# A change to a kernel

A Trainium2 kernel in raw Bass. Each change is traced through the code before it is run; then its result is given, and at the end why.

## The inputs

From the reference program:

~~~python
D_MODEL = 1024
BATCH = 1
SEQ = 512
DEPTH = 1
CTX_LEN = 256
GRID_W = 64
A_CHUNK = 2 * GRID_W
A_WIDTH = D_MODEL
A_GROUPS = 8
A_GROUP_DIM = A_WIDTH // A_GROUPS
GLA_HEADS = 4
GLA_DK = D_MODEL // 2
GLA_DV = D_MODEL
GLA_HEAD_K = GLA_DK // GLA_HEADS
GLA_HEAD_V = GLA_DV // GLA_HEADS
GLA_GATE_RANK = 16
GLA_TAU = 16.0
GLA_CHUNK = 64
N_EXPERTS = 16
N_EXPERT_GROUPS = 4
EXPERTS_PER_GROUP = N_EXPERTS // N_EXPERT_GROUPS
TOP_K = 2
D_EXPERT = 3 * D_MODEL // 2
MOE_BLOCK = 128
EPS = 1e-6
IN_SIZES = (2 * A_WIDTH, GLA_DK, GLA_DK, GLA_DV, GLA_DV, GLA_GATE_RANK, GLA_GATE_RANK, 2 * D_MODEL)
IN_COLS = sum(IN_SIZES)
DEPTH_2 = 2
N_MIXERS = 2
S5_GROUP = 16
S5_GROUPS = D_MODEL // S5_GROUP
S5_STATE = 64
N_HEADS = 16
HEAD_DIM = D_MODEL // N_HEADS
IDX_HEADS = 8
IDX_DIM = 64
TOPK_MAX = 256
Q_BLOCK = 128
ROPE_THETA = 10000.0
D_FF = ((8 * D_MODEL // 3 + 255) // 256) * 256
N_S5 = (DEPTH_2 + 1) // 2
N_DSA = DEPTH_2 // 2
_drawn_inputs = setup_inputs
def setup_inputs(seed=0):
    out = dict(first_inputs(seed))
    for name, value in second_inputs(seed + 1).items():
        if name != "x":
            out[name + "_2"] = value
    return out
def setup_inputs(seed=0):
    import zlib
    import numpy as np
    out = dict(_drawn_inputs(seed))
    spreads = {}
    factors = {'g_norm1': 4.681,
     'g_norm2': 2.763,
     'gla_norm_g': 8.0,
     'sgu_ln_g': 4.347,
     'sgu_ln_b': 8.0,
     'sgu_b': 8.0,
     'b_branch': 8.0,
     'g_final': 3.181,
     's5_lambda_re_2': 8.0,
     'dsa_q_norm_2': 8.0,
     'dsa_k_norm_2': 8.0,
     'norm_mix_2': 2.796}
    for name, (base, spread) in spreads.items():
        noise = np.random.default_rng([zlib.crc32(name.encode()), seed]).standard_normal(out[name].shape)
        drawn = base * np.exp(spread * noise) if base else spread * noise
        out[name] = jnp.asarray(drawn.astype(out[name].dtype))
    for name, factor in factors.items():
        out[name] = (out[name] * factor).astype(out[name].dtype)
    return out
~~~

## The kernel

This version passes the check below. Parts that the changes do not touch are left out, as marked.

~~~python
from contextlib import ExitStack
import numpy as np
import concourse.bass as bass
from concourse import mybir
F32 = mybir.dt.float32
F32R = mybir.dt.float32r
I32 = mybir.dt.int32
U32 = mybir.dt.uint32
ALU = mybir.AluOpType
ACT = mybir.ActivationFunctionType
AX = mybir.AxisListType
P = 128
D = 1024
KT = D // P
T = 512
TC = 256
TA = T + TC
NTX, NTC = T // P, TC // P
EPS = 1e-6
HEADS, HK, HV = 4, 128, 256
RANK = 16
GC = 64
NE, NG, EG = 16, 4, 4
FE = 1536
FET = FE // P
BLK = 128
NBLK = 2 * T // BLK + NE
FF = 2816
FFT = FF // P
S5G, S5H, S5P, S5T = 64, 16, 64, 8
S5C = T // S5T
AH, HD = 16, 64
IH = 8
TOPK = 128
# ... lines 35 to 38 left out
KF = 1024
COLS = {}
_at = 0
for _name, _n in (("b_mod", 48), ("g_norm1", 8), ("g_norm2", 8), ("gla_g", 8), ("b_branch", 16),
                  ("g_final", 8), ("b_gate2", 8), ("s5_d", 8), ("norm_mix", 16), ("norm_ffn", 16),
                  ("c", 16), ("qk_gain", 2)):
# ... lines 45 to 51 left out
def unit_table(stream, depth):
    at, table = 0, {}
# ... lines 54 to 70 left out
JOBS_A = ["ssx", "ssc"] + [f"modrow{n}" for n in range(4)] + ["mod1", "lrx", "lrc"]
JOBS_A += [f"k{s}{h}" for h in range(HEADS) for s in "xc"] + ["mod2"]
JOBS_A += [f"la{s}{d}{h}" for d in range(2) for h in range(HEADS) for s in "xc"]
# ... lines 74 to 96 stand in the diff
JOBS_A += ["ss2", "route"] + [f"tok{t}{n}" for t in range(NTX) for n in range(2)] + ["rank"]
JA = {name: n for n, name in enumerate(JOBS_A)}
assert len(JA) == len(JOBS_A)
# ... lines 100 to 139 left out
    return dict(xbuf=dram("xbuf", (NBLK + 1) * BLK, D), ybuf=dram("ybuf", NBLK * BLK, D),
                ud=dram("ud", S5G, S5H, S5T, S5C), kd=dram("kd", S5G, S5H, 2 * S5T, S5H),
                yd=dram("yd", S5G, S5H, S5T, S5C))
# ... lines 143 to 165 left out
    half = np.pi / 2
# ... lines 167 to 183 left out
    chunk, order = [-1, False], phase["order"]
# ... lines 185 to 192 left out
        slot, at = reach(key, n)
        return slot[:, at, :]
    def wide(key, n):
        slot, at = reach(key, n)
        return slot[:, at:at + 4, :].rearrange("p a b -> p (a b)")
    def mm(o, lhsT, rhs, start, stop):
        ins = pe.matmul(o, lhsT, rhs, start=start, stop=stop)
# ... lines 200 to 203 left out
    def opened(name):
        n = jobs[name]
        assert n == order[0], name
        order[0] += 1
        if n >= 8:
            pe.wait_ge(phase["bank_free"][n % 8], n // 8)
        return psum[n % 8]
    def by_columns(name, key, rhs, n, m=P, depth=KT):
        ps = opened(name)
        for kt in range(depth):
            ins = mm(ps[0:m, 0:n], unit(key, kt)[:, 0:m], rhs(kt), kt == 0, kt == depth - 1)
        ins.then_inc(phase["bank_done"], 1)
# ... lines 216 to 226 left out
    parts, jobs, order, half = phase["parts"], phase["jobs"], phase["order"], [-1, False]
# ... lines 228 to 235 left out
        ins = pe.matmul(o, lhsT, rhs, start=start, stop=stop)
# ... lines 237 to 240 left out
    def opened(name):
        n = jobs[name]
        assert n == order[0], name
        order[0] += 1
        pe.wait_ge(phase["bank_free"][n % 8], n // 8)
        return psum[n % 8]
    def by_columns(name, key, moving, depth=KT, split_before=None):
        ps = opened(name)
        for kt in range(depth):
            (whigh, wlow), at = reach(key, kt)
            if split_before is not None:
                pe.wait_ge(phase["split_ready"], split_before + kt + 1)
            high, low = moving(kt)
            mm(ps[:], wlow[:, at, :], high, kt == 0, False)
            mm(ps[:], whigh[:, at, :], high, False, False)
            ins = mm(ps[:], whigh[:, at, :], low, False, kt == depth - 1)
        ins.then_inc(phase["bank_done"], 1)
# ... lines 258 to 270 left out
def block_kernel(nc, io, out, scratch):
    with ExitStack() as ctx:
# ... lines 273 to 294 left out
        psum = [ctx.enter_context(nc.psum_tensor(f"bank{b}", [P, 512], F32)) for b in range(8)]
        def page(first, *shape):
            n = int(np.prod(shape))
            of, base = (ring_pages, 0) if first < RING_PAGES else (arena, RING_PAGES)
            at = int((first - base) * KF)
            view = of[:, at:at + n]
            names = "abcde"[:len(shape)]
            if len(shape) == 1:
                return view
            return view.rearrange(f"p ({' '.join(names)}) -> p {' '.join(names)}",
                                  **{k: v for k, v in zip(names[1:], shape[1:])})
        ident = sb("ident", [P, P])
        ones = sb("ones", [P, P])
        tri = sb("tri", [P, P])
        gmask = sb("gmask", [P, 2, P], U32)
# ... lines 310 to 314 left out
        eps = sb("eps", [P, 1])
        blast = sb("blast", [P, 2, 48])
        decay = sb("decay", [P, 2, 48])
# ... lines 318 to 324 left out
        best1, best2, gscore, before = (sb(n, [P, NTX * NG]) for n in ("best1", "best2", "gscore", "before"))
# ... lines 326 to 331 left out
        brow = sb("brow", [1, NE])
        wiw = sb("wiw", [P, KT, IH])
# ... lines 334 to 337 left out
        def col(name, j=0):
            return cols[:, COLS[name][0] + j:COLS[name][0] + j + 1]
# ... lines 340 to 346 left out
        vv = page(23, NTX + NTC, D)
        la = [page(29, HEADS, TA), page(32, HEADS, TA)]
        qin = [page(35, HEADS, T), qq]
        kin = [page(37, HEADS, T), kk[:, :, 0:T]]
# ... lines 351 to 353 left out
        lr = page(46, TA)
# ... lines 355 to 368 stand in the diff
        sgb, sga = page(26, KT, T), page(43, KT, T)
# ... lines 370 to 381 left out
        bank_done = sem("bank_done")
        bank_free = [sem(f"bank_free_{b}") for b in range(8)]
        s_const, s_cols, s_x, s_ctx, s_late = (sem(n) for n in ("s_const", "s_cols", "s_x", "s_ctx", "s_late"))
# ... lines 385 to 399 stand in the diff
            eng.wait_ge(bank_done, JOBS[name] + 1)
            return psum[JOBS[name] % 8]
        def free(name):
            return bank_free[JOBS[name] % 8]
# ... lines 404 to 452 left out
        st = page(42, 2, T)
# ... lines 454 to 459 left out
        qT, kT = page(16, KT, T), page(20, KT, T)
# ... lines 461 to 464 left out
        bias = [page(32, T), page(43, T)]
# ... lines 466 to 472 left out
        oT = page(38, KT, T)
# ... lines 474 to 484 left out
        RS = rs_b
# ... lines 486 to 527 left out
        def copied(eng, ins, done, count, name):
            ins.then_inc(done, 1)
            eng.wait_ge(done, count)
            eng.sem_inc(free(name), 1)
        block = ctx.enter_context(nc.Block())
        @block.sync
        def _(sp):
# ... lines 535 to 566 left out
            for c in range(CHUNKS_A, CHUNKS_A + CHUNKS_B):
                if c == CHUNKS_A + RING_A:
# ... lines 569 to 580 left out
                    for s in range(S5T):
                        lo = (1 + s) * S5H
                        sp.dma_start(mflat[16 * s:16 * s + 16], kflat[:, :, lo:lo + P]).then_inc(mt_in, 16)
# ... lines 584 to 589 left out
        @block.gpsimd
# ... lines 591 to 598 stand in the diff
                    pool.wait_ge(S["mod_used"], c - RING_M + 1)
                pool.dma_start(ring_m[c % RING_M], io["mod2"][c]).then_inc(mod_in[c % RING_M], 16)
            pool.wait_ge(bank_done, JA["ssx"] + 1)
            nc.gpsimd.memset(zero, 0.0).then_inc(pool_step, 1)
            pool.wait_ge(pool_step, 1)
            spread = zero.unsqueeze(1).to_broadcast([P, 4, D // 4])
# ... lines 605 to 615 stand in the diff
                steps[0] += 1
                ins.then_inc(pool_step, 1)
                pool.wait_ge(pool_step, steps[0])
            pool.wait_ge(bank_done, JA["wb7"] + 1)
            pool.dma_start(phase[:], io["s5_phase"]).then_inc(S["b_s5_in"], 16)
            pool.dma_start(sp5[:, 0:3, :], io["s5_lam"]).then_inc(S["b_s5_in"], 16)
# ... lines 622 to 628 stand in the diff
                for t in range(NTX):
                    pool.indirect_dma_start(scratch["xbuf"],
# ... lines 631 to 676 left out
        def _(pe):
            unit, wide, mm, opened, by_columns, by_rows = products(pe, psum, phase_a)
# ... lines 679 to 686 left out
            for n in range(4):
                ps = opened(f"modrow{n}")
# ... lines 689 to 695 stand in the diff
                ins = pe.transpose(ps[:, 2 * b:2 * b + 2], modrow[0:2, b // 4, (b % 4) * P:(b % 4 + 1) * P],
                                   ident[0:2, 0:2])
            ins.then_inc(bank_done, 1)
            hx = lambda kt: h1[:, kt, 0:T]
# ... lines 700 to 718 left out
            for h in range(HEADS):
                by_columns(f"q{h}", ("q", h), hx, T)
# ... lines 721 to 791 stand in the diff
                    ins = pe.matmul(ps[:, t * P:(t + 1) * P], zv[:, t, j * P:(j + 1) * P], wsp[:, j, :],
                                    start=True, stop=True)
                ins.then_inc(bank_done, 1)
            pe.wait_ge(S["ob_ready"], KT)
# ... lines 796 to 1040 left out
        def _(act):
            steps = [0]
            def link(ins):
                steps[0] += 1
                ins.then_inc(act_step, 1)
                act.wait_ge(act_step, steps[0])
# ... lines 1047 to 1064 left out
            for kt in range(KT):
                for s, (a, b) in enumerate(((0, T), (T, TA))):
                    nc.scalar.activation(h1[:, kt, a:b], h1[:, kt, a:b], ACT.Identity, bias=modc[:, kt, s:s + 1],
                                         scale=scale1[:, kt, s:s + 1]).then_inc(S["h1_ready"], 1)
# ... lines 1069 to 1077 left out
            for d in range(2):
                act.wait_ge(S["z_ready"], d + 1)
                zf = la[d].rearrange("p a b -> p (a b)")
# ... lines 1081 to 1086 left out
                if d == 0:
                    for h in range(HEADS):
                        ps = result(act, f"q{h}")
                        nc.scalar.activation(qq[:, h, :], ps[:], ACT.Copy, scale=float(HK) ** -0.5) \
                            .then_inc(free(f"q{h}"), 1)
                nc.scalar.activation(ebx, la[d][:, :, 0:T], ACT.Exp, scale=1.0 / 16).then_inc(S["eb_full"], 1)
                act.wait_ge(S["eb_used"], 2 * d + 1)
                nc.scalar.activation(ebx, la[d][:, :, 0:T], ACT.Exp, scale=-1.0 / 16).then_inc(S["eb_full"], 1)
                act.wait_ge(S["kexp_in"], d + 1)
                nc.scalar.activation(zf, zf, ACT.Exp, scale=1.0 / 16).then_inc(S["kexp_out"], 1)
            n_v = 0
            for n in range(2):
                for t in range(NTX + NTC):
                    ps = result(act, f"v{n}{t}")
                    nc.scalar.activation(vv[:, t, n * 512:(n + 1) * 512], ps[:], ACT.Copy).then_inc(S["v_ready"], 1)
# ... lines 1102 to 1136 stand in the diff
                    act.wait_ge(S["ob_ready"], j - 1)
                nc.scalar.activation(rtmp[:, j % 2, :], ps[:], ACT.Silu).then_inc(S["silu_r"], 1)
                act.wait_ge(S["silu_r"], j + 1)
                act.sem_inc(free(f"r{j}"), 1)
            n_z = 0
            for n in range(2):
                for t in range(NTX):
                    ps = result(act, f"zv{n}{t}")
                    nc.scalar.activation(zv[:, t, n * 512:(n + 1) * 512], ps[:], ACT.Gelu_apprx_tanh) \
                        .then_inc(S["gelu_done"], 1)
                    n_z += 1
                    act.wait_ge(S["gelu_done"], n_z)
                    act.sem_inc(free(f"zv{n}{t}"), 1)
            for j in range(KT):
                ps = result(act, f"zu{j}")
# ... lines 1152 to 1158 stand in the diff
                    ps = result(act, f"{w}{j}")
                    nc.scalar.activation(dst[:, j, :], ps[:], ACT.Sigmoid, bias=col("b_branch", first + j)) \
                        .then_inc(S[key], 1)
                    act.wait_ge(S[key], j + 1)
                    act.sem_inc(free(f"{w}{j}"), 1)
# ... lines 1164 to 1167 left out
            nc.scalar.activation(sp5[:, 8:12, :], sp5[:, 8:12, :], ACT.Sin).then_inc(S["b_coef_exp"], 1)
# ... lines 1169 to 1175 stand in the diff
                nc.scalar.activation(h2[:, kt, :], h2[:, kt, :], ACT.Identity, bias=modc[:, 24 + kt, 0:1],
                                     scale=scale2[:, kt:kt + 1]).then_inc(S["h2_ready"], 1)
            act.wait_ge(S["logit_max"], 1)
            nc.scalar.activation(prob[:], prob[:], ACT.Exp).then_inc(S["logit_exp"], 1)
            for t in range(NTX):
                for n in range(2):
                    ps = result(act, f"tok{t}{n}")
                    nc.scalar.activation(tok[:, t, n * 512:(n + 1) * 512], ps[:], ACT.Copy).then_inc(S["tok_ready"], 1)
                    act.wait_ge(S["tok_ready"], 2 * t + n + 1)
                    act.sem_inc(free(f"tok{t}{n}"), 1)
            n_blocks = load_plan(act)
            def expert_high(c, half, used, landed):
# ... lines 1188 to 1190 left out
                at = slice(half * D, (half + 1) * D)
# ... lines 1192 to 1201 left out
            with act.Fori(0, n_blocks) as i:
# ... lines 1203 to 1239 left out
                act.dma_start(scratch["ybuf"][bass.ds(i * BLK, BLK), :], yrow).then_inc(S["y_stored"], 16)
# ... lines 1241 to 1244 left out
            def squared(n, wait, count):
                for kt in range(KT):
# ... lines 1247 to 1253 stand in the diff
            for t in range(KT):
                for i in range(2):
                    ps = result(act, f"qt{t}{i}").rearrange("p (g n) -> p g n", g=4)
                    q = qt[:, 4 * i:4 * i + 4, :, :]
                    nc.scalar.activation(q[:, :, 0, :], ps, ACT.Copy).then_inc(S["b_qt_ready"], 1)
# ... lines 1259 to 1393 left out
        def _(dve):
# ... lines 1395 to 1398 left out
            def link(ins):
                part(ins)
                dve.wait_ge(dve_step, steps[0])
# ... lines 1402 to 1425 left out
            for c in range(2 * KT):
                kt, half = c // 2, modacc[:, c % 2 * 2 * D:(c % 2 + 1) * 2 * D]
# ... lines 1428 to 1436 left out
            link(nc.vector.tensor_tensor(modc[:, 16:48, 0], ps[:, 0:32], colspan("b_mod")[:, 16:48], ALU.add))
# ... lines 1438 to 1447 stand in the diff
                        name = f"la{s}{d}{h}"
                        ps = result(dve, name)
                        link(nc.vector.tensor_scalar(la[d][:, h, a:b], ps[:, 0:b - a], col("b_gate2", 4 * d + h), None,
# ... lines 1451 to 1457 stand in the diff
                link(nc.vector.scalar_tensor_tensor(out=zf, in0=zf, scalar=0.0, in1=eb, op0=ALU.min, op1=ALU.subtract))
                for h in range(HEADS):
# ... lines 1460 to 1477 left out
                def keys_in():
                    nc.vector.tensor_tensor(kin[d], kk[:, :, 0:T], ebx, ALU.mult).then_inc(S["eb_used"], 1)
# ... lines 1480 to 1485 left out
                dve.wait_ge(S["kexp_out"], d + 1)
# ... lines 1487 to 1554 stand in the diff
                link(nc.vector.bn_stats(stats[:, 1, :], zv[:, t, 512:D]))
# ... lines 1556 to 1564 stand in the diff
                link(nc.vector.tensor_tensor(zv[:, t, :], zv[:, t, :], lng, ALU.mult))
                nc.vector.tensor_tensor(zv[:, t, :], zv[:, t, :], lnb, ALU.add).then_inc(S["zv_ready"], 1)
            dve.wait_ge(S["gelu_done"], 2 * NTX + KT)
            for j in range(KT):
# ... lines 1569 to 1572 left out
                dve.sem_inc(free(f"mix{j}"), 1)
# ... lines 1574 to 1646 left out
            for g in range(0, S5G, 16):
# ... lines 1648 to 1653 left out
                link(nc.vector.tensor_tensor(b0, b0, t0, ALU.subtract))
# ... lines 1655 to 1660 stand in the diff
                                               op0=ALU.mult, op1=ALU.add).then_inc(S["x1_ready"], 1)
                dve.wait_ge(S["x1_ready"], j + 1)
                dve.sem_inc(free(f"wout{j}"), 1)
# ... lines 1664 to 1670 stand in the diff
                .then_inc(S["normed2"], 1)
            ps = result(dve, "route")
            link(nc.vector.tensor_copy(prob[:], ps[:, 0:NTX * NE].rearrange("p (t e) -> p t e", t=NTX)))
            dve.sem_inc(free("route"), 1)
# ... lines 1675 to 1793 left out
            for j in range(KT):
                ps = result(dve, f"y{j}")
                n_x2 += 1
                copied(dve, nc.vector.scalar_tensor_tensor(out=x[:, j, :], in0=ps[:], scalar=modc[:, 40 + j, 0:1],
# ... lines 1798 to 1804 stand in the diff
                                               op0=ALU.mult, op1=ALU.mult).then_inc(done, 1)
# ... lines 1806 to 2015 left out
def layouts(inputs):
    g = {k: np.asarray(v) for k, v in inputs.items()}
    io = {}
# ... lines 2019 to 2037 left out
    io["ident"] = np.eye(P, dtype=np.float32)
# ... lines 2039 to 2046 stand in the diff
# ... lines 2047 to 2061 left out
    io = {n[3:]: nc.dram_tensor(n, a.shape, mybir.dt.from_np(a.dtype), kind="ExternalInput").ap()
          for n, a in arrays.items()}
# ... lines 2064 to 2067 left out
~~~

## The check

Each version is built for the chip and then run in the instruction-level simulator with its race detector on. The run must end, and the outputs must be finite and agree with the reference within bounds. A version can fail by a data race, a semaphore race, a deadlock, NaN or inf, wrong values, a read of memory that it has not written, or a refusal by the build. The simulator fills memory that was never written with NaN and refuses most reads of bytes that still belong to an earlier tile. The race detector takes semaphore waits and drains, with what follows from them, as order. Queue order serves between TensorE's matmuls and transposes, except in the row-tile case below; on another engine it does not order a compute instruction's write after an earlier compute instruction's read, whatever the distance. It also counts as data races, when nothing orders them, two engines on one PSUM bank and 32-partition quadrant, reads included; two matmuls from different row tiles of one tiling mode into one bank and quadrant; and two Pool instructions in which different Q7 cores both read or both write the same 16 partitions, the cores being counted from each operand's start partition. A wait on an engine's compute instruction covers its earlier compute instructions. Most reads of SBUF or PSUM bytes last written under another tensor's name are refused, padding included.

## Change 1, to the kernel above

~~~diff
--- before.py
+++ after.py
@@ -74,23 +74,24 @@
 JOBS_A += [f"q{h}" for h in range(HEADS)]
 JOBS_A += [f"v{n}{t}" for n in range(2) for t in range(NTX + NTC)]
 def gla_steps():
-    for i in range(NTC + NTX):
+    for i in range(NTC + NTX - 1):
         for d in range(2):
             x = i >= NTC
             n, m = (NTX, i - NTC) if x else (NTC, i)
-            yield d, (m if d == 0 else n - 1 - m), x, ((0, 1) if d == 0 else (1, 0)), i == NTC + NTX - 1
+            yield d, (m if d == 0 else n - 1 - m), x, i == 0
 GLA = list(gla_steps())
-for _i in range(-1, len(GLA)):
+OUT_TILES = (1, 2, 0, 3)
+JOBS_A += [f"kT{GLA[0][0]}{GLA[0][2]}{GLA[0][1]}"]
+for _i, (_d, _m, _x, _) in enumerate(GLA):
     if _i + 1 < len(GLA):
-        _d, _m, _x, _, _ = GLA[_i + 1]
-        JOBS_A += [f"kT{_d}{_x}{_m}"] + ([f"att{_d}{_m}"] if _x else [])
-    if _i < 0:
-        continue
-    _d, _m, _x, _cs, _last = GLA[_i]
-    for _n, _c in enumerate(_cs):
-        JOBS_A += ([f"o{_d}{_m}{_c}"] if _x else [])
-        JOBS_A += [] if _last and _n == 1 else [f"st{_d}{_x}{_m}{_c}{_i}" for _i in range(2)]
-JOBS_A += [f"on{h}" for h in range(HEADS)] + [f"r{j}" for j in range(KT)]
+        JOBS_A += [f"kT{GLA[_i + 1][0]}{GLA[_i + 1][2]}{GLA[_i + 1][1]}"]
+    if _i < NTX:
+        JOBS_A += [f"att{d}{_i}" for d in range(2)]
+    JOBS_A += [f"st{_d}{_x}{_m}{i}" for i in range(2)]
+JOBS_A += [f"o{m}{i}" for m in OUT_TILES for i in range(2)]
+JOBS_A += ["r0", "r1"]
+for _j in range(KT):
+    JOBS_A += [f"oT{_j}"] + ([f"r{_j + 2}"] if _j + 2 < KT else [])
 JOBS_A += [f"zv{n}{t}" for n in range(2) for t in range(NTX)]
 JOBS_A += [f"{w}{j}" for w in ("zu", "gb", "ga") for j in range(KT)]
 JOBS_A += [f"{w}{j}" for w in ("mix", "wb") for j in range(KT)] + [f"wa{j}" for j in range(KT)] + [f"wout{j}" for j in range(KT)]
@@ -355,14 +356,18 @@
         eb = page(39, HEADS * TA)
         restart = page(42, TA)
         oo = page(39, KT, T)
-        state = page(43, 2, HEADS, HV)
-        kst = page(45, 2, HEADS * P)
-        att = page(46, 2, HEADS * P)
+        state = [[page(39 + 4 * d + m, HEADS, HV) for m in range(NTX)] for d in range(2)]
+        kst = page(11, 2, HEADS * P)
+        att, attb = page(8, NTX, HEADS * P), page(10, 2, HEADS * P)
+        att_all = page(8, 3 * KF)
+        cross = [page(47 + d, HEADS, NTX, GC) for d in range(2)]
+        ot = page(29, NTX, D)
+        junk = [page(18 + n / 4, HV) if n < 12 else page(37 + (n - 12) / 4, HV) for n in range(NTX * HEADS)]
+        ssq, rso = page(38, NTX * HEADS), page(38.25, NTX * HEADS)
         wsp = page(47, KT, P)
         lng, lnb = page(48, D), page(36, D)
         bsp = page(30, KT, P)
         sqo = page(31, KT, T)
-        rso = page(37, HEADS, T)
         rtmp = page(35, 2, T)
         zv = page(18, NTX, D)
         zu = page(22, KT, T)
@@ -385,15 +390,14 @@
         dve_step, act_step, pool_step = sem("dve_step"), sem("act_step"), sem("pool_step")
         names = ("csilu_ready", "mod1_ready", "squares", "variance", "root", "normed1", "h1_ready", "lr_ready",
                  "v_ready", "z_ready", "softplus", "b_ready", "eb_full", "eb_used", "kexp_in", "kexp_out",
-                 "decay_ready", "gla_in", "kst_ready", "att_ready", "state_zero", "o_first", "o_done",
-                 "sqo_ready", "silu_r", "ob_ready", "gelu_done", "zv_ready",
+                 "decay_ready", "gla_in", "kst_ready", "att_ready", "att_zero", "q_scaled", "o_squared", "o_root", "o_normed",
+                 "silu_r", "ob_ready", "gelu_done", "zv_ready",
                  "sgb_ready", "sga_ready", "zu_ready", "y_ready", "x1_ready",
                  "normed2", "h2_ready", "tok_ready", "logit_max", "logit_exp", "onehot", "plan_ready",
                  "mod_used", "modrow_ready", "zeros_stored", "rows_stored", "slots_ready")
         S = {n: sem(n) for n in names}
         state_sem = [sem(f"state_ready_{d}") for d in range(2)]
         mod_in = [sem(f"mod_weights_in_{r}") for r in range(RING_M)]
-        att_flat = att.rearrange("p a b -> p (a b)")
         phase_a = dict(ring=ring_a, weights_in=weights_in, weights_used=weights_used, units=UNITS,
                        bank_done=bank_done, bank_free=bank_free, jobs=JOBS, order=[0])
         def result(eng, name):
@@ -591,8 +595,7 @@
         def _(pool):
             for dst, src in ((ident[:], io["ident"]), (tri[:], io["tri"]),
                              (gmask[:], io["gmask"]), (wgate[:], io["wgate"]), (wrt[:], io["wrouter"]),
-                             (brow[:], io["b_router"]), (wiw[:], io["wiw"]), (wsp, io["sgu_w"]),
-                             (lng, io["sgu_ln_g"].partition_broadcast(P))):
+                             (brow[:], io["b_router"]), (wiw[:], io["wiw"])):
                 pool.dma_start(dst, src).then_inc(s_const, 16)
             for c in range(2 * KT):
                 if c >= RING_M:
@@ -605,11 +608,17 @@
             for b in range(NBLK + 1):
                 pool.dma_start(scratch["xbuf"][b * BLK:(b + 1) * BLK, :].rearrange("r (a b) -> r a b", a=4), spread) \
                     .then_inc(S["zeros_stored"], 16)
-            for b in range(NBLK):
-                pool.dma_start(scratch["ybuf"][b * BLK:(b + 1) * BLK, :].rearrange("r (a b) -> r a b", a=4), spread) \
-                    .then_inc(S["zeros_stored"], 16)
-            pool.wait_ge(bank_done, JA["on0"])
+            pool.wait_ge(S["normed1"], 1)
+            nc.gpsimd.memset(att_all, 0.0).then_inc(S["att_zero"], 1)
+            pool.wait_ge(bank_done, JA[f"att1{NTX - 1}"] + 1)
+            pool.dma_start(wsp, io["sgu_w"]).then_inc(s_late, 16)
+            pool.dma_start(lng, io["sgu_ln_g"].partition_broadcast(P)).then_inc(s_late, 16)
+            pool.wait_ge(S["zeros_stored"], 16 * (NBLK + 1))
+            pool.dma_start(scratch["ybuf"], scratch["xbuf"][0:NBLK * BLK, :]).then_inc(S["zeros_stored"], 16)
+            pool.wait_ge(bank_done, JA[f"o{OUT_TILES[-1]}1"] + 1)
+            pool.dma_start(x, io["xt"].rearrange("k p t -> p k t")).then_inc(s_late, 16)
             pool.dma_start(lnb, io["sgu_ln_b"].partition_broadcast(P)).then_inc(s_late, 16)
+            pool.wait_ge(bank_done, JA[f"oT{KT - 1}"] + 1)
             pool.dma_start(bsp.rearrange("p a b -> p (a b)"), io["sgu_b"].partition_broadcast(P)).then_inc(s_late, 16)
             steps = [1]
             def link(ins):
@@ -622,7 +631,7 @@
             pool.wait_ge(S["y_ready"], KT)
             pool.dma_start(cc, io["s5_c"]).then_inc(S["b_s5_in"], 16)
             pool.dma_start(bb, io["s5_b"]).then_inc(S["b_s5_in"], 16)
-            pool.wait_ge(S["zeros_stored"], 16 * (2 * NBLK + 1))
+            pool.wait_ge(S["zeros_stored"], 16 * (NBLK + 2))
             pool.wait_ge(S["tok_ready"], 2 * NTX)
             pool.wait_ge(S["slots_ready"], 1)
             for k in range(2):
@@ -689,7 +698,7 @@
                 for kt in range(KT):
                     ins = mm(ps[0:2, :], csilu[:, kt, :], wide(("mod", n), 4 * kt), kt == 0, kt == KT - 1)
                 ins.then_inc(bank_done, 1)
-            pe.wait_ge(s_const, 16 * 9)
+            pe.wait_ge(s_const, 16 * 7)
             pe.wait_ge(S["modrow_ready"], 4)
             ps = opened("mod1")
             for b in range(16):
@@ -721,71 +730,71 @@
             for n in range(2):
                 by_rows([f"v{n}{t}" for t in range(NTX + NTC)], ("v", n), h1, range(NTX + NTC))
             pe.wait_ge(S["v_ready"], 2 * (NTX + NTC))
-            pe.wait_ge(S["state_zero"], 1)
-            n_kst, n_att, n_state = 0, 0, [0, 0]
-            def keys_and_scores(i):
-                d, m, is_x, _, _ = GLA[i]
+            def keys(i):
+                d, m, is_x, _ = GLA[i]
                 at = (0 if is_x else T) + m * P
                 pe.wait_ge(S["gla_in"], d + 1)
                 ps = opened(f"kT{d}{is_x}{m}")
                 for h in range(HEADS):
                     ins = pe.transpose(ps[:, h * P:(h + 1) * P], la[d][:, h, at:at + P], ident[:])
                 ins.then_inc(bank_done, 1)
-                if is_x:
-                    ps = opened(f"att{d}{m}")
-                    for h in range(HEADS):
-                        ins = pe.matmul(ps[:, h * P:(h + 1) * P], kin[d][:, h, at:at + P], qin[d][:, h, at:at + P],
-                                        start=True, stop=True)
+            def scores(d, m):
+                at, first = m * P, d
+                pe.wait_ge(S["gla_in"], d + 1)
+                ps = opened(f"att{d}{m}")
+                for h in range(HEADS):
+                    pe.matmul(ps[:, h * P:(h + 1) * P], kin[d][:, h, at:at + P], qin[d][:, h, at:at + P],
+                              start=True, stop=True)
+                    second = at + GC * (1 - first)
+                    ins = pe.matmul(ps[GC * first:GC * first + GC, h * P + GC * (1 - first):h * P + GC * (2 - first)],
+                                    cross[d][:, h, m, :], qin[d][:, h, second:second + GC], start=True, stop=True)
+                ins.then_inc(bank_done, 1)
+            keys(0)
+            for i, (d, m, is_x, _) in enumerate(GLA):
+                if i + 1 < len(GLA):
+                    keys(i + 1)
+                if i < NTX:
+                    scores(0, i)
+                    scores(1, i)
+                pe.wait_ge(S["kst_ready"], i + 1)
+                tile = m if is_x else NTX + m
+                for half in range(2):
+                    ps = opened(f"st{d}{is_x}{m}{half}")
+                    for h in (2 * half, 2 * half + 1):
+                        ins = pe.matmul(ps[:, (h % 2) * HV:(h % 2 + 1) * HV], kst[:, i % 2, h * P:(h + 1) * P],
+                                        vv[:, tile, h * HV:(h + 1) * HV], start=True, stop=True)
                     ins.then_inc(bank_done, 1)
-            keys_and_scores(0)
-            for i, (d, m, is_x, cs, last) in enumerate(GLA):
-                at = (0 if is_x else T) + m * P
-                tile = m if is_x else NTX + m
-                if i + 1 < len(GLA):
-                    keys_and_scores(i + 1)
-                if is_x:
-                    n_att += 1
-                    pe.wait_ge(S["att_ready"], n_att)
-                n_kst += 1
-                pe.wait_ge(S["kst_ready"], n_kst)
-                for n, c in enumerate(cs):
-                    lo = 64 * c
-                    if is_x:
-                        ps = opened(f"o{d}{m}{c}")
-                        pe.wait_ge(state_sem[d], n_state[d])
-                        for h in range(HEADS):
-                            for half in range(2):
-                                o = ps[:, (2 * h + half) * GC:(2 * h + half + 1) * GC]
-                                f = h * HV + half * P
-                                pe.matmul(o, vv[lo:lo + 64, tile, f:f + P],
-                                          att[lo:lo + 64, d, h * P + lo:h * P + lo + 64], start=True, stop=False)
-                                ins = pe.matmul(o, state[:, d, h, half * P:(half + 1) * P],
-                                                qin[d][:, h, at + lo:at + lo + GC], start=False, stop=True)
-                        ins.then_inc(bank_done, 1)
-                    if last and n == 1:
-                        continue
-                    for i in range(2):
-                        ps = opened(f"st{d}{is_x}{m}{c}{i}")
-                        for h in (2 * i, 2 * i + 1):
-                            ins = pe.matmul(ps[:, (h % 2) * HV:(h % 2 + 1) * HV],
-                                            kst[lo:lo + 64, d, h * P:(h + 1) * P],
-                                            vv[lo:lo + 64, tile, h * HV:(h + 1) * HV], start=True, stop=True)
-                        ins.then_inc(bank_done, 1)
-                    n_state[d] += 4
-            pe.wait_ge(S["sqo_ready"], 1)
-            for h in range(HEADS):
-                ps = opened(f"on{h}")
-                for i in range(2):
-                    ins = pe.matmul(ps[:], ones[:], sqo[:, 2 * h + i, :], start=(i == 0), stop=(i == 1))
+            pe.wait_ge(S["att_ready"], NTX)
+            pe.wait_ge(S["q_scaled"], 2)
+            for m in OUT_TILES:
+                tokens = slice(m * P, (m + 1) * P)
+                for d in range(2):
+                    pe.wait_ge(state_sem[d], HEADS * (1 + (m if d == 0 else NTX - 1 - m)))
+                for half in range(2):
+                    ps = opened(f"o{m}{half}")
+                    for h in (2 * half, 2 * half + 1):
+                        o = ps[:, (h % 2) * HV:(h % 2 + 1) * HV]
+                        pe.matmul(o, att[:, m, h * P:(h + 1) * P], vv[:, m, h * HV:(h + 1) * HV], start=True, stop=False)
+                        pe.matmul(o, qin[0][:, h, tokens], state[0][m][:, h, :], start=False, stop=False)
+                        ins = pe.matmul(o, qin[1][:, h, tokens], state[1][m][:, h, :], start=False, stop=True)
+                    ins.then_inc(bank_done, 1)
+            for j in range(2):
+                by_columns(f"r{j}", ("r", j), hx, T)
+            pe.wait_ge(S["o_normed"], NTX)
+            for j in range(KT):
+                ps = opened(f"oT{j}")
+                for t in range(NTX):
+                    ins = pe.transpose(ps[:, t * P:(t + 1) * P], ot[:, t, j * P:(j + 1) * P], ident[:])
                 ins.then_inc(bank_done, 1)
-            for j in range(KT):
-                by_columns(f"r{j}", ("r", j), hx, T)
+                if j + 2 < KT:
+                    by_columns(f"r{j + 2}", ("r", j + 2), hx, T)
             for n in range(2):
                 by_rows([f"zv{n}{t}" for t in range(NTX)], ("zv", n), h1, range(NTX))
             for w in ("zu", "gb", "ga"):
                 for j in range(KT):
                     by_columns(f"{w}{j}", (w, j), hx, T)
             pe.wait_ge(S["zv_ready"], NTX)
+            pe.wait_ge(s_late, 80)
             for j in range(KT):
                 ps = opened(f"mix{j}")
                 for t in range(NTX):
@@ -1102,35 +1111,21 @@
                     n_v += 1
                     act.wait_ge(S["v_ready"], n_v)
                     act.sem_inc(free(f"v{n}{t}"), 1)
-            step = [0, 0]
-            n_first = 0
-            def keys(i):
-                d, m, is_x, _, _ = GLA[i]
+            for i, (d, m, is_x, _) in enumerate(GLA):
                 ps = result(act, f"kT{d}{is_x}{m}")
-                nc.scalar.activation(kst[:, d, :], ps[:], ACT.Copy).then_inc(S["kst_ready"], 1)
+                nc.scalar.activation(kst[:, i % 2, :], ps[:], ACT.Copy).then_inc(S["kst_ready"], 1)
                 act.wait_ge(S["kst_ready"], i + 1)
                 act.sem_inc(free(f"kT{d}{is_x}{m}"), 1)
-            keys(0)
-            for i, (d, m, is_x, cs, last) in enumerate(GLA):
-                if i + 1 < len(GLA):
-                    keys(i + 1)
-                for c in cs:
-                    if is_x:
-                        if step[d] < 4:
-                            if n_first == 0:
-                                act.wait_ge(S["zeros_stored"], 16 * (2 * NBLK + 1))
-                            ps = result(act, f"o{d}{m}{c}")
-                            nc.scalar.activation(oo[:, :, m * P + c * GC:m * P + c * GC + GC],
-                                                 ps.rearrange("p (f t) -> p f t", t=GC), ACT.Copy) \
-                                .then_inc(S["o_first"], 1)
-                            n_first += 1
-                            act.wait_ge(S["o_first"], n_first)
-                            act.sem_inc(free(f"o{d}{m}{c}"), 1)
-                        step[d] += 1
-            act.wait_ge(S["o_done"], 8)
-            nc.scalar.activation(sqo, oo, ACT.Square).then_inc(S["sqo_ready"], 1)
-            act.wait_ge(S["variance"], 2 + HEADS)
-            nc.scalar.activation(rso, rso, ACT.Sqrt).then_inc(S["root"], 1)
+            for n, m in enumerate(OUT_TILES):
+                for h in range(HEADS):
+                    ps = result(act, f"o{m}{h // 2}")
+                    at = HEADS * m + h
+                    nc.scalar.activation(junk[at], ps[:, (h % 2) * HV:(h % 2 + 1) * HV], ACT.Square,
+                                         accum_out=ssq[:, at:at + 1]).then_inc(S["o_squared"], 1)
+                act.wait_ge(S["o_squared"], HEADS * (n + 1))
+                heads = slice(HEADS * m, HEADS * (m + 1))
+                nc.scalar.activation(rso[:, heads], ssq[:, heads], ACT.Sqrt, bias=eps[:], scale=1.0 / HV) \
+                    .then_inc(S["o_root"], 1)
             for j in range(KT):
                 ps = result(act, f"r{j}")
                 if j >= 2:
@@ -1152,7 +1147,7 @@
                 nc.scalar.activation(zu[:, j, :], ps[:], ACT.Gelu_apprx_tanh).then_inc(S["gelu_done"], 1)
                 act.wait_ge(S["gelu_done"], 2 * NTX + j + 1)
                 act.sem_inc(free(f"zu{j}"), 1)
-            act.wait_ge(S["variance"], 2 + HEADS + NTX)
+            act.wait_ge(S["variance"], 2 + NTX)
             nc.scalar.activation(varz[:], varz[:], ACT.Sqrt).then_inc(S["root"], 1)
             for w, dst, key, first in (("gb", sgb, "sgb_ready", KT), ("ga", sga, "sga_ready", 0)):
                 for j in range(KT):
@@ -1169,7 +1164,7 @@
             for kt in range(KT):
                 act.wait_ge(S["x1_ready"], kt + 1)
                 nc.scalar.activation(sqo[:, kt, :], x[:, kt, :], ACT.Square).then_inc(S["squares"], 1)
-            act.wait_ge(S["variance"], 3 + HEADS + NTX)
+            act.wait_ge(S["variance"], 3 + NTX)
             nc.scalar.activation(rs2, rs2, ACT.Sqrt).then_inc(S["root"], 1)
             act.wait_ge(S["normed2"], 1)
             for kt in range(KT):
@@ -1247,7 +1242,7 @@
                     act.wait_ge(wait, count - KT + kt + 1)
                     nc.scalar.activation(sqb[n][:, kt, :], x[:, kt, :], ACT.Square).then_inc(S["b_sq_full"], 1)
                 ps = result(act, f"sn{n}")
-                copied(act, nc.scalar.activation(RS[:], ps[:], ACT.Sqrt, bias=eps[:], scale=1.0 / D), S["root"], 5 + n,
+                copied(act, nc.scalar.activation(RS[:], ps[:], ACT.Sqrt, bias=eps[:], scale=1.0 / D), S["root"], 4 + n,
                        f"sn{n}")
             squared(0, S["b_x2_ready"], KT)
             squared(1, S["b_x2_ready"], 2 * KT)
@@ -1438,10 +1433,8 @@
             dve.sem_inc(free("mod2"), 1)
             link(nc.vector.tensor_scalar(scale2[:], modc[:, 32:40, 0], 1.0, None, ALU.add))
             link(nc.vector.tensor_tensor(scale2[:], scale2[:], colspan("g_norm2"), ALU.mult))
-            link(nc.vector.memset(state, 0.0))
             link(nc.vector.memset(restart, 1.0))
             link(nc.vector.memset(restart[:, 0::GC], 0.0))
-            dve.sem_inc(S["state_zero"], 1)
             for d in range(2):
                 for h in range(HEADS):
                     for s, a, b in (("x", 0, T), ("c", T, TA)):
@@ -1451,7 +1444,6 @@
                                                      ALU.add))
                         dve.sem_inc(free(name), 1)
                 dve.sem_inc(S["z_ready"], 1)
-            link(nc.vector.memset(att_flat, 0.0))
             for d in range(2):
                 zf = la[d].rearrange("p a b -> p (a b)")
                 dve.wait_ge(S["softplus"], d + 1)
@@ -1487,68 +1479,77 @@
                 link(nc.vector.tensor_tensor(zf, kk.rearrange("p a b -> p (a b)"), zf, ALU.mult))
                 if d == 1:
                     keys_in()
+                pairs = zf.rearrange("p (n c t) -> p n c t", c=2, t=GC)
+                per_tile = decay[:, d, :].rearrange("p (n c) -> p n c", c=2)
+                first, second = d, 1 - d
+                link(nc.vector.tensor_copy(cross[d], la[d][:, :, 0:T].rearrange(
+                    "p h (m c t) -> p h m c t", c=2, t=GC)[:, :, :, first, :]))
+                dve.wait_ge(S["decay_ready"], d + 1)
+                link(nc.vector.tensor_tensor(pairs[:, :, first, :], pairs[:, :, first, :],
+                                             per_tile[:, :, second].unsqueeze(2).to_broadcast([P, 24, GC]), ALU.mult))
+                link(nc.vector.tensor_copy(blast[:, d, 24:40].rearrange("p (h m) -> p h m", h=HEADS),
+                                           per_tile.rearrange("p (h m) c -> p h m c", h=HEADS)[:, :, 0:NTX, first]))
+                link(nc.vector.tensor_tensor(blast[:, d, 0:24], per_tile[:, :, 0], per_tile[:, :, 1], ALU.mult))
                 dve.sem_inc(S["gla_in"], 1)
-            step = [0, 0]
+            dve.wait_ge(s_const, 16 * 7)
+            dve.wait_ge(S["att_zero"], 1)
             n_state = [0, 0]
-            dve.wait_ge(s_const, 16 * 9)
-            dve.wait_ge(S["decay_ready"], 2)
-            n_masked = [0]
-            def masked_scores(i):
-                d, m, is_x, _, _ = GLA[i]
-                if is_x:
-                    name = f"att{d}{m}"
+            def masked_scores(d, m):
+                ps = result(dve, f"att{d}{m}")
+                dst = att[:, m, :] if d == 0 else attb[:, m % 2, :]
+                link(nc.vector.copy_predicated(dst.rearrange("p (h t) -> p h t", h=HEADS),
+                                               gmask[:, d, :].unsqueeze(1).to_broadcast([P, HEADS, P]),
+                                               ps.rearrange("p (h t) -> p h t", h=HEADS)))
+                dve.sem_inc(free(f"att{d}{m}"), 1)
+            for i, (d, m, is_x, fresh) in enumerate(GLA):
+                if i < NTX:
+                    masked_scores(0, i)
+                    masked_scores(1, i)
+                    nc.vector.tensor_tensor(att[:, i, :], att[:, i, :], attb[:, i % 2, :], ALU.add) \
+                        .then_inc(S["att_ready"], 1)
+                if i == NTX:
+                    for e in range(2):
+                        q = qin[e].rearrange("p h (m c t) -> p (h m) c t", c=2, t=GC)[:, :, 1 - e, :]
+                        nc.vector.tensor_tensor(q, q, blast[:, e, 24:40].unsqueeze(2).to_broadcast([P, HEADS * NTX, GC]),
+                                                ALU.mult) \
+                            .then_inc(S["q_scaled"], 1)
+                if d == 0 and is_x and m == 2:
+                    dve.wait_ge(S["zeros_stored"], 16 * (NBLK + 1))
+                into = state[d][(0 if d == 0 else NTX - 1) if not is_x else (m + 1 if d == 0 else m - 1)]
+                for half in range(2):
+                    name = f"st{d}{is_x}{m}{half}"
                     ps = result(dve, name)
-                    nc.vector.copy_predicated(att[:, d, :].rearrange("p (h t) -> p h t", h=HEADS),
-                                              gmask[:, d, :].unsqueeze(1).to_broadcast([P, HEADS, P]),
-                                              ps.rearrange("p (h t) -> p h t", h=HEADS)).then_inc(S["att_ready"], 1)
-                    n_masked[0] += 1
-                    dve.wait_ge(S["att_ready"], n_masked[0])
-                    dve.sem_inc(free(name), 1)
-            masked_scores(0)
-            for i, (d, m, is_x, cs, last) in enumerate(GLA):
-                if i + 1 < len(GLA):
-                    masked_scores(i + 1)
-                for n, c in enumerate(cs):
-                    if is_x:
-                        at = m * P + c * GC
-                        if step[d] >= 4:
-                            name = f"o{d}{m}{c}"
-                            ps = result(dve, name)
-                            dve.wait_ge(S["o_first"], 8)
-                            link(nc.vector.tensor_tensor(oo[:, :, at:at + GC], oo[:, :, at:at + GC],
-                                                         ps.rearrange("p (f t) -> p f t", t=GC), ALU.add))
-                            dve.sem_inc(free(name), 1)
-                            dve.sem_inc(S["o_done"], 1)
-                        step[d] += 1
-                    if last and n == 1:
-                        continue
-                    chunk = (0 if is_x else 8) + 2 * m + c
-                    for half in range(2):
-                        name = f"st{d}{is_x}{m}{c}{half}"
-                        ps = result(dve, name)
-                        for h in (2 * half, 2 * half + 1):
+                    for h in (2 * half, 2 * half + 1):
+                        new = ps[:, (h % 2) * HV:(h % 2 + 1) * HV]
+                        if fresh:
+                            link(nc.vector.tensor_copy(into[:, h, :], new))
+                        else:
+                            n = h * 6 + (m if is_x else NTX + m)
                             nc.vector.scalar_tensor_tensor(
-                                out=state[:, d, h, :], in0=state[:, d, h, :],
-                                scalar=decay[:, d, h * 12 + chunk:h * 12 + chunk + 1],
-                                in1=ps[:, (h % 2) * HV:(h % 2 + 1) * HV], op0=ALU.mult, op1=ALU.add) \
+                                out=into[:, h, :], in0=(state[d][m] if is_x else into)[:, h, :],
+                                scalar=blast[:, d, n:n + 1], in1=new, op0=ALU.mult, op1=ALU.add) \
                                 .then_inc(state_sem[d], 1)
                             n_state[d] += 1
                             dve.wait_ge(state_sem[d], n_state[d])
-                        dve.sem_inc(free(name), 1)
-            for h in range(HEADS):
-                ps = result(dve, f"on{h}")
-                nc.vector.tensor_scalar(rso[:, h, :], ps[:], 1.0 / HV, EPS, ALU.mult, ALU.add).then_inc(S["variance"], 1)
-                dve.wait_ge(S["variance"], 2 + h + 1)
-                dve.sem_inc(free(f"on{h}"), 1)
-            dve.wait_ge(S["root"], 2)
-            link(nc.vector.reciprocal(rso, rso))
-            for j in range(KT):
-                link(nc.vector.scalar_tensor_tensor(out=oo[:, j, :], in0=oo[:, j, :], scalar=col("gla_g", j),
-                                                    in1=rso[:, j // 2, :], op0=ALU.mult, op1=ALU.mult))
+                    dve.sem_inc(free(name), 1)
+            for n, m in enumerate(OUT_TILES):
+                heads = slice(HEADS * m, HEADS * (m + 1))
+                dve.wait_ge(S["o_root"], n + 1)
+                link(nc.vector.reciprocal(rso[:, heads], rso[:, heads]))
+                for half in range(2):
+                    ps = result(dve, f"o{m}{half}")
+                    for h in (2 * half, 2 * half + 1):
+                        link(nc.vector.tensor_scalar(ot[:, m, h * HV:(h + 1) * HV], ps[:, (h % 2) * HV:(h % 2 + 1) * HV],
+                                                     rso[:, HEADS * m + h:HEADS * m + h + 1], None, ALU.mult))
+                    dve.sem_inc(free(f"o{m}{half}"), 1)
+                dve.sem_inc(S["o_normed"], 1)
             for j in range(KT):
                 dve.wait_ge(S["silu_r"], j + 1)
-                nc.vector.tensor_tensor(oo[:, j, :], oo[:, j, :], rtmp[:, j % 2, :], ALU.mult) \
-                    .then_inc(S["ob_ready"], 1)
+                ps = result(dve, f"oT{j}")
+                nc.vector.scalar_tensor_tensor(out=oo[:, j, :], in0=ps[:], scalar=col("gla_g", j), in1=rtmp[:, j % 2, :],
+                                               op0=ALU.mult, op1=ALU.mult).then_inc(S["ob_ready"], 1)
+                dve.wait_ge(S["ob_ready"], j + 1)
+                dve.sem_inc(free(f"oT{j}"), 1)
             for t in range(NTX):
                 dve.wait_ge(S["gelu_done"], NTX + t + 1)
                 link(nc.vector.bn_stats(stats[:, 0, :], zv[:, t, 0:512]))
@@ -1556,9 +1557,9 @@
                 link(nc.vector.bn_aggr(meanvar[:, t, :], stats[:]))
                 nc.vector.tensor_scalar(varz[:, t:t + 1], meanvar[:, t, 1:2], EPS, None, ALU.add) \
                     .then_inc(S["variance"], 1)
-            dve.wait_ge(S["root"], 3)
+            dve.wait_ge(S["root"], 2)
             link(nc.vector.reciprocal(varz[:], varz[:]))
-            dve.wait_ge(s_late, 32)
+            dve.wait_ge(s_late, 80)
             for t in range(NTX):
                 link(nc.vector.tensor_scalar(zv[:, t, :], zv[:, t, :], meanvar[:, t, 0:1], varz[:, t:t + 1],
                                              ALU.subtract, ALU.mult))
@@ -1655,6 +1656,7 @@
                 link(nc.vector.tensor_tensor(b1, b1, wr, ALU.mult))
                 link(nc.vector.tensor_tensor(b1, b1, t1, ALU.add))
             link(nc.vector.tensor_scalar(cc[64:128], cc[64:128], -1.0, None, ALU.mult))
+            dve.wait_ge(s_late, 80)
             for j in range(KT):
                 ps = result(dve, f"wout{j}")
                 nc.vector.scalar_tensor_tensor(out=x[:, j, :], in0=ps[:], scalar=modc[:, 16 + j, 0:1], in1=x[:, j, :],
@@ -1664,7 +1666,7 @@
             dve.sem_inc(weights_used, 1)
             ps = result(dve, "ss2")
             nc.vector.tensor_scalar(rs2, ps[:], 1.0 / D, EPS, ALU.mult, ALU.add).then_inc(S["variance"], 1)
-            dve.wait_ge(S["root"], 4)
+            dve.wait_ge(S["root"], 3)
             dve.sem_inc(free("ss2"), 1)
             link(nc.vector.reciprocal(rs2, rs2))
             nc.vector.tensor_tensor(h2, x, rs2.unsqueeze(1).to_broadcast([P, KT, T]), ALU.mult) \
@@ -1798,7 +1800,7 @@
                                                            in1=x[:, j, :], op0=ALU.mult, op1=ALU.add),
                        S["b_x2_ready"], n_x2, f"y{j}")
             def rms(n):
-                dve.wait_ge(S["root"], 4 + n + 1)
+                dve.wait_ge(S["root"], 3 + n + 1)
                 link(nc.vector.reciprocal(RS[:], RS[:]))
             def normed(dst, kt, gain, done, count):
                 nc.vector.scalar_tensor_tensor(out=dst[:, kt, :], in0=x[:, kt, :], scalar=gain, in1=RS[:],
@@ -2039,8 +2041,7 @@
     io["ones"] = np.ones((P, P), np.float32)
     i = np.arange(P)
     io["tri"] = (i[:, None] < i[None, :]).astype(np.float32)
-    same = (i[:, None] // GC) == (i[None, :] // GC)
-    io["gmask"] = np.ascontiguousarray(np.stack([same & (i[:, None] <= i[None, :]), same & (i[:, None] >= i[None, :])],
+    io["gmask"] = np.ascontiguousarray(np.stack([i[:, None] <= i[None, :], i[:, None] >= i[None, :]],
                                                 axis=1).astype(np.uint32))
     wg = np.zeros((64, 2, 512), np.float32)
     wg[0:RANK, 0] = g["w_gate2"][0, 0]
~~~

### Trace

1. The hunks in order:
   - The `GLA` list and `JOBS_A` become one step per 128-token tile: kT, att, st, then o, r and oT jobs.
   - The pages change: `state` 39-46, `kst` 11, `att` 8-9, `attb` 10, `cross` 47-48, `ot` 29-32, `junk` 18-20 and 37, `ssq`/`rso` in 38.
   - Four semaphore names go and five come.
   - Pool: two constants move to `s_late`, `att_all` gets a memset, `ybuf` is filled from `xbuf`, and `x` is reloaded.
   - PE: `s_const` 144 becomes 112, with new scores, states, outputs and transposes.
   - ACT: kT copies and Square with `accum_out`. Its `variance`/`root` counts shift.
   - DVE: cross keys, tile decays, masks, states and normalisation. `gmask` is widened.

2. Job order. `range(5)` gives ten steps: (0,0,F),(1,1,F),(0,1,F),(1,0,F),(0,0,T),(1,3,T),(0,1,T),(1,2,T),(0,2,T),(1,1,T). Both lists start kT, kT, att00, att10, st, st. At i=4 both have kT(5) and two st. At i=9 there is no next kT and two st remain. Then come eight o jobs in `OUT_TILES` order, r0, r1, and oT0, r2 up to oT5, r7, oT6, oT7. The PE loops issue exactly this, so the assertion in `opened` holds.

3. Does bank rotation deadlock? ACT frees kT, and DVE frees att then st in PE order. DVE leaves its GLA loop before touching o, and that loop waits on no o job. For r2 ACT waits `ob_ready` 1, which is oT0 on DVE, needing `silu_r` 1. oT0 precedes r2 on PE, so no cycle forms.

4. `kst[:, i % 2, :]`: can ACT overwrite a slot that PE still reads? kT(i) is issued after st(i-2). ACT waits for kT(i) in `bank_done`, and PE matmuls complete in program order, so the slot is free. PE then waits `kst_ready` i+1.

5. The score arithmetic. For d=0, rows 0-63 by columns 64-127 are overwritten with `cross[0]` times the second-half q. For d=1, rows 64-127 by columns 0-63 take `second = at`. `cross` is copied before `pairs` is scaled, so it holds k·exp(blast-b), the right factor between chunks. The remaining wrong block is non-causal and `gmask` drops it. The partial matmul starts at partition 64 with 64 columns, a legal column tile. Both matmuls have K=128, so there is no row-tile conflict. The Trainium skill's PSUM page says `first_mm` clears bits, not data, and no group is left open here.

6. Decays. `per_tile` has n = h*6+tile, from the old index h*12+chunk. First-chunk keys gain the second chunk's decay. `blast[:, d, 0:24]` holds the product and 24:40 the first chunk's decay for q. DVE waits `decay_ready` d+1 before overwriting `blast`, and the old code's wait for 2 fits one increment per direction. q scaling comes at i=4, after DVE has consumed att13, the last unscaled read. PE waits `q_scaled` 2.

7. States. For d=0: fresh into page 39, then 4 increments at ctx1, 8 after x0, 12 after x1, 16 after x2. Tile m waits 4(1+m). For d=1 tile 3 needs 4 and tile 0 needs 16; x1 supplies the last. Fresh copies are linked. `in0` is `state[d][m]` and the output is m±1, so no tile's incoming state is lost.

8. `att`. Pool zeroes pages 8-10 and DVE waits `att_zero`. `attb[:, i % 2]` is rewritten two steps after its add, whose own completion DVE does not wait for. Is that write after read open? The linked st copies or state waits of step i come between, and a wait covers earlier DVE instructions. PE waits `att_ready` 4.

9. Pages 8-11 belong to an earlier tenant. The x definition is left out; the reload into `x` points to it. The memset waits `normed1` 1, when x has been normalised; the incrementing lines are left out. Earlier squares are ordered through the sums that feed that norm. The reload waits for the last o job, by which time PE has read `att` and `kst`, and DVE's `attb` reads preceded `att_ready`. DVE waits `s_late` 80 before wout.

10. Other overlaps:
   - `cross` sits where `wsp` and `lng` were resident from the start, so nobody else used it meanwhile. Both loads now wait for att13, after the last cross read.
   - `lnb` (36) waits for the last o, which ends `qin[0]`. `bsp` (30) waits for oT7, which ends `ot`.
   - `rtmp` (35) is written after r0, behind every o.
   - `oo` (39-42) is written from oT, after every state read.
   - `junk` 18-20.75 is three pages, the size of `kk`, whose definition is left out. If `kk` is there, scores are finished; page 37 is `kin[0]`, also finished.
   - `ot` replaces `la` after all kT.

11. `zero`: ACT's old guard before `oo` is gone. DVE waits 16*25 = 400 before writing `state[0][3]`, page 42, and its later `oo` writes follow. Could the 26th DMA help meet 400? Pool itself waits 400 before issuing it, so no. The scatter waits 16*26 = 416, exactly 25+1. ACT's `ybuf` stores lose their direct wait, but the rows they compute come from the scatter issued after 416.

12. Counts. `s_late` gets wsp, lng, x, lnb and bsp: 5*16 = 80, the value all three printed waits use. `s_const` loses two from nine: 112. `variance` loses four: 2+4 for varz, 3+4 for rs2. `root` is 1, 2 varz, 3 rs2, then 4+n; DVE waits 3+n+1, which agrees. Pool's `steps=[1]` stands because the new memset uses `att_zero`.

13. Outputs. att, vv and two q·state matmuls accumulate per head in disjoint columns, each group closed before the next `start`. ACT squares both halves, waits `o_squared`, and posts `o_root`. DVE reads the banks only after that, so ACT and DVE never share a bank unordered. `accum_out` gives the sum, and Sqrt with 1/HV and eps matches the old norm. `gla_g` is per feature and is applied after the transpose, on partitions. Operands are fp32, each instruction has at most one PSUM tensor input, and Pool touches no PSUM.

14. Weighing: the riskiest new accesses are the writes into x's pages and the junk over `kk`. The printed waits `normed1`, `att_zero`, o31 and `s_late` 80 close the first. The second rests on page definitions left out, which the sizes support. No printed line gives a failure, so the forecast is that the version completes and agrees.

Verdict before the run: it passes the check (chance of passing: 77 in 100).

### Result

The version passed the check.

## Why change 1 passed

A near version deadlocked:

~~~text
DeadlockException: Deadlock detected!
simulate(): machine quiescent with 18 timeline(s) still parked — deadlock:
  The program has branches, so an instruction said to be still to come may never run.
  Core 0: PE is stuck at I-1569 (EventSemaphore, just before kernel.py:775): state_ready_1 (Sem169) is 16 and must be >= 20. Everything found on this core that adds to it has run; DVE I-12458 (TensorScalarPtr, kernel.py:1526) is the last in program order.
  Core 0: DVE is stuck at I-12494 (Reciprocal, kernel.py:1536)
~~~

From that version to this one (the hunks that bear on the fault; 5 others are left out):

~~~diff
--- before.py
+++ after.py
@@ -768,5 +770,5 @@
                 tokens = slice(m * P, (m + 1) * P)
                 for d in range(2):
-                    pe.wait_ge(state_sem[d], HEADS * (2 + (m if d == 0 else NTX - 1 - m)))
+                    pe.wait_ge(state_sem[d], HEADS * (1 + (m if d == 0 else NTX - 1 - m)))
                 for half in range(2):
                     ps = opened(f"o{m}{half}")
~~~

Each direction makes five `GLA` steps. The `fresh` one uses `tensor_copy` under `link`, which adds nothing to `state_sem`. The second context tile and three x tiles add four each, so `state_sem[d]` ends at 4 + 12 = 16.

The easiest break is PE's wait. `HEADS * (1 + (m if d == 0 else NTX - 1 - m))` asks for 4, 8, 12 and 16 along a direction's scan. Each value is reached exactly when DVE has written that tile's incoming state, and the largest equals the total.

The near version had `2 +` there, as if the fresh copies counted. In `OUT_TILES` order, tile 1 asks 12 and 16 and tile 2 asks 16 and 12, all reachable. Tile 0 asks 8 and then 20 from direction 1. That is the message: `state_ready_1` is 16 "and must be >= 20", with every adder run. DVE, stuck at a Reciprocal, likely waits on `o_root` for that tile. The rule comes from the code and the message: a wait above the sum of all increments never passes.

The near version's five other differing hunks are not printed here, and the message names nothing from them.

On a chip. No chip run of this version is shown, and a pass in the simulator leaves that open.

The trace in hindsight. The forecast was right. Step 7 decided it: it took the fresh copies as adding nothing, counted 4, 8, 12 and 16, and matched them to "Tile m waits 4(1+m)" with tile 0 of direction 1 needing 16. Step 14 ranked other accesses as riskiest, though the near version failed at step 7's line.



Steps 9, 10 and 11 rested on left-out definitions of `x`, `kk` and `zero`, and step 9 also on the lines that increment `normed1`. The pass settles those doubts for the simulator only. It also bears out step 11's 400 and 416 and step 12's 80.

To carry over. When a recurrence's first step becomes a plain copy that does not signal, recount every increment of its semaphore per direction and check that the largest wait, in the order the consumer issues them, does not exceed the total.
